# SSM head decay path: heads taken two at a time, decay moved to the scalar engine, dt folded into x, skip and cross-chunk terms applied earlier, smaller DMA scratch

A Trainium2 kernel in Tile, reviewed for correctness before it was run.

## The reference

~~~python
import math
import jax, jax.numpy as jnp
from jax import lax
import numpy as np
D_MODEL = 2048
BATCH = 1
SEQ = 256
DEPTH = 2
N_MIXERS = 2
N_MLA_LAYERS = (DEPTH + 1) // 2
N_SSM_LAYERS = DEPTH // 2
D_FF = 4 * D_MODEL
RMS_EPS = 1e-6
MLA_HEADS = 16
QK_NOPE_DIM = 128
QK_ROPE_DIM = 64
QK_HEAD_DIM = QK_NOPE_DIM + QK_ROPE_DIM
V_HEAD_DIM = 128
Q_LORA_RANK = 512
KV_LORA_RANK = 512
MLA_IN_DIM = Q_LORA_RANK + KV_LORA_RANK + QK_ROPE_DIM
ROPE_THETA = 10000.0
Q_BLOCK = 128
SSM_EXPAND = 2
SSM_D_INNER = SSM_EXPAND * D_MODEL
SSM_HEAD_DIM = 64
SSM_HEADS = SSM_D_INNER // SSM_HEAD_DIM
SSM_GROUPS = 8
SSM_HEADS_PER_GROUP = SSM_HEADS // SSM_GROUPS
SSM_STATE = 128
SSM_CONV_WIDTH = 4
SSM_CHUNK = 256
SSM_CONV_DIM = SSM_D_INNER + 2 * SSM_GROUPS * SSM_STATE
SSM_IN_DIM = SSM_D_INNER + SSM_CONV_DIM + SSM_HEADS
kernel_name = "hybrid_mla_mamba2_sqrelu_trunk"
def rms_norm(x, g):
    xf = x.astype(jnp.float32)
    y = xf * lax.rsqrt(jnp.mean(xf * xf, axis=-1, keepdims=True) + RMS_EPS)
    return (y * g.astype(jnp.float32)).astype(x.dtype)
def rope_tables(positions):
    inv_freq = ROPE_THETA ** (-jnp.arange(0, QK_ROPE_DIM, 2, dtype=jnp.float32) / QK_ROPE_DIM)
    ang = positions.astype(jnp.float32)[..., None] * inv_freq
    return jnp.cos(ang), jnp.sin(ang)
def apply_rope(x, cos, sin):
    x1, x2 = jnp.split(x, 2, axis=-1)
    c = cos[:, :, None, :].astype(x.dtype)
    s = sin[:, :, None, :].astype(x.dtype)
    return jnp.concatenate([x1 * c - x2 * s, x2 * c + x1 * s], axis=-1)
def causal_block_attention(q, k, v):
    B, S, H, Dq = q.shape
    n_blk = S // Q_BLOCK
    scale = Dq ** -0.5
    q_blocks = q.reshape(B, n_blk, Q_BLOCK, H, Dq).transpose(1, 0, 2, 3, 4)
    k_pos = jnp.arange(S)
    def one_block(args):
        blk_idx, q_blk = args
        s = jnp.einsum('bqhd,bkhd->bhqk', q_blk, k, preferred_element_type=jnp.float32) * scale
        q_pos = blk_idx * Q_BLOCK + jnp.arange(Q_BLOCK)
        mask = k_pos[None, :] <= q_pos[:, None]
        p = jax.nn.softmax(jnp.where(mask, s, -jnp.inf), axis=-1).astype(v.dtype)
        return jnp.einsum('bhqk,bkhd->bqhd', p, v)
    o = lax.map(one_block, (jnp.arange(n_blk), q_blocks))
    return o.transpose(1, 0, 2, 3, 4).reshape(B, S, H, v.shape[-1])
def mla_mixer(h, cos, sin, w_in, q_norm_g, w_uq, kv_norm_g, w_ukv, qn_g, kn_g, w_o):
    B, S, _ = h.shape
    a = h @ w_in
    c_q, c_kv, k_rope = jnp.split(a, [Q_LORA_RANK, Q_LORA_RANK + KV_LORA_RANK], axis=-1)
    q = (rms_norm(c_q, q_norm_g) @ w_uq).reshape(B, S, MLA_HEADS, QK_HEAD_DIM)
    kv = (rms_norm(c_kv, kv_norm_g) @ w_ukv).reshape(B, S, MLA_HEADS, QK_NOPE_DIM + V_HEAD_DIM)
    k_nope, v = jnp.split(kv, [QK_NOPE_DIM], axis=-1)
    k_rope = jnp.broadcast_to(k_rope[:, :, None, :], (B, S, MLA_HEADS, QK_ROPE_DIM))
    k = jnp.concatenate([k_nope, k_rope], axis=-1)
    q = rms_norm(q, qn_g)
    k = rms_norm(k, kn_g)
    q = jnp.concatenate([q[..., :QK_NOPE_DIM], apply_rope(q[..., QK_NOPE_DIM:], cos, sin)], axis=-1)
    k = jnp.concatenate([k[..., :QK_NOPE_DIM], apply_rope(k[..., QK_NOPE_DIM:], cos, sin)], axis=-1)
    o = causal_block_attention(q, k, v)
    return o.reshape(B, S, MLA_HEADS * V_HEAD_DIM) @ w_o
def causal_depthwise_conv(x, w, b):
    C = x.shape[-1]
    out = lax.conv_general_dilated(
        x, w[:, None, :], window_strides=(1,), padding=[(SSM_CONV_WIDTH - 1, 0)],
        dimension_numbers=('NWC', 'WIO', 'NWC'), feature_group_count=C)
    return out + b
def ssd_chunked_scan(x, dt, a, b, c):
    B, S, G, HG, P = x.shape
    N = b.shape[-1]
    L = math.gcd(S, SSM_CHUNK)
    nc = S // L
    xdt = x.astype(jnp.float32) * dt[..., None]
    log_a = dt * a
    def to_chunks(t):
        return t.reshape((B, nc, L) + t.shape[2:]).swapaxes(0, 1)
    xs = (to_chunks(xdt), to_chunks(log_a),
          to_chunks(b.astype(jnp.float32)), to_chunks(c.astype(jnp.float32)))
    tril = jnp.tril(jnp.ones((L, L), dtype=bool))
    def chunk_step(state, inp):
        x_c, la_c, b_c, c_c = inp
        cum = jnp.cumsum(la_c, axis=1)
        diff = cum[:, :, None] - cum[:, None, :]
        decay = jnp.exp(jnp.where(tril[None, :, :, None, None], diff, -jnp.inf))
        cb = jnp.einsum('blgn,bsgn->blsg', c_c, b_c)
        y_diag = jnp.einsum('blsgh,bsghp->blghp', cb[..., None] * decay, x_c)
        y_off = jnp.einsum('blgn,bghpn->blghp', c_c, state) * jnp.exp(cum)[..., None]
        decay_to_end = jnp.exp(cum[:, -1:] - cum)
        new_state = state * jnp.exp(cum[:, -1])[..., None, None] + jnp.einsum(
            'blgn,blghp->bghpn', b_c, x_c * decay_to_end[..., None])
        return new_state, y_diag + y_off
    state0 = jnp.zeros((B, G, HG, P, N), jnp.float32)
    _, ys = lax.scan(chunk_step, state0, xs)
    return ys.swapaxes(0, 1).reshape(B, S, G, HG, P)
def ssm_mixer(h, w_in, conv_w, conv_b, dt_bias, a_log, d_skip, norm_g, w_out):
    B, S, _ = h.shape
    zxbcdt = h @ w_in
    z, xbc, dt = jnp.split(zxbcdt, [SSM_D_INNER, SSM_D_INNER + SSM_CONV_DIM], axis=-1)
    xbc = jax.nn.silu(causal_depthwise_conv(xbc, conv_w, conv_b))
    xs, b_in, c_in = jnp.split(xbc, [SSM_D_INNER, SSM_D_INNER + SSM_GROUPS * SSM_STATE], axis=-1)
    xs = xs.reshape(B, S, SSM_GROUPS, SSM_HEADS_PER_GROUP, SSM_HEAD_DIM)
    b_in = b_in.reshape(B, S, SSM_GROUPS, SSM_STATE)
    c_in = c_in.reshape(B, S, SSM_GROUPS, SSM_STATE)
    dt = jax.nn.softplus(dt.astype(jnp.float32) + dt_bias.astype(jnp.float32))
    dt = dt.reshape(B, S, SSM_GROUPS, SSM_HEADS_PER_GROUP)
    a = -jnp.exp(a_log.astype(jnp.float32)).reshape(SSM_GROUPS, SSM_HEADS_PER_GROUP)
    y = ssd_chunked_scan(xs, dt, a, b_in, c_in)
    y = y + d_skip.astype(jnp.float32).reshape(SSM_GROUPS, SSM_HEADS_PER_GROUP)[..., None] * xs.astype(jnp.float32)
    y = y.reshape(B, S, SSM_D_INNER) * jax.nn.silu(z.astype(jnp.float32))
    y = y.reshape(B, S, SSM_GROUPS, SSM_D_INNER // SSM_GROUPS)
    y = y * lax.rsqrt(jnp.mean(y * y, axis=-1, keepdims=True) + RMS_EPS)
    y = (y.reshape(B, S, SSM_D_INNER) * norm_g.astype(jnp.float32)).astype(h.dtype)
    return y @ w_out
def squared_relu_mlp(h, w_in, w_out):
    u = jax.nn.relu(h @ w_in)
    return (u * u) @ w_out
def setup_inputs(seed: int = 0) -> dict:
    key = jax.random.key(seed)
    ks = jax.random.split(key, 24)
    f32 = jnp.float32
    res_scale = (2 * DEPTH) ** -0.5
    def w(k, shape, fan_in, scale=1.0):
        return jax.random.normal(k, shape, f32) * (scale * fan_in ** -0.5)
    def gain(k, shape):
        return 1.0 + 0.02 * jax.random.normal(k, shape, f32)
    NA, NB = N_MLA_LAYERS, N_SSM_LAYERS
    x = jax.random.normal(ks[0], (BATCH, SEQ, D_MODEL), f32)
    offset = jax.random.randint(ks[1], (BATCH, 1), 0, 4096, dtype=jnp.int32)
    positions = offset + jnp.arange(SEQ, dtype=jnp.int32)[None, :]
    dt0 = jnp.exp(jax.random.uniform(ks[17], (NB, SSM_HEADS), f32,
                                     minval=math.log(1e-3), maxval=math.log(1e-1)))
    return {
        "x": x,
        "positions": positions,
        "mix_norm_g": gain(ks[2], (DEPTH, D_MODEL)),
        "mlp_norm_g": gain(ks[3], (DEPTH, D_MODEL)),
        "mlp_w_in": w(ks[4], (DEPTH, D_MODEL, D_FF), D_MODEL),
        "mlp_w_out": w(ks[5], (DEPTH, D_FF, D_MODEL), D_FF, res_scale),
        "mla_w_in": w(ks[6], (NA, D_MODEL, MLA_IN_DIM), D_MODEL),
        "mla_q_norm_g": gain(ks[7], (NA, Q_LORA_RANK)),
        "mla_w_uq": w(ks[8], (NA, Q_LORA_RANK, MLA_HEADS * QK_HEAD_DIM), Q_LORA_RANK),
        "mla_kv_norm_g": gain(ks[9], (NA, KV_LORA_RANK)),
        "mla_w_ukv": w(ks[10], (NA, KV_LORA_RANK, MLA_HEADS * (QK_NOPE_DIM + V_HEAD_DIM)), KV_LORA_RANK),
        "mla_qk_norm_q": gain(ks[11], (NA, QK_HEAD_DIM)),
        "mla_qk_norm_k": gain(ks[12], (NA, QK_HEAD_DIM)),
        "mla_w_o": w(ks[13], (NA, MLA_HEADS * V_HEAD_DIM, D_MODEL), MLA_HEADS * V_HEAD_DIM, res_scale),
        "ssm_w_in": w(ks[14], (NB, D_MODEL, SSM_IN_DIM), D_MODEL),
        "ssm_conv_w": w(ks[15], (NB, SSM_CONV_WIDTH, SSM_CONV_DIM), SSM_CONV_WIDTH),
        "ssm_conv_b": 0.02 * jax.random.normal(ks[16], (NB, SSM_CONV_DIM), f32),
        "ssm_dt_bias": dt0 + jnp.log(-jnp.expm1(-dt0)),
        "ssm_a_log": jnp.log(jax.random.uniform(ks[18], (NB, SSM_HEADS), f32, minval=1.0, maxval=16.0)),
        "ssm_d": gain(ks[19], (NB, SSM_HEADS)),
        "ssm_norm_g": gain(ks[20], (NB, SSM_D_INNER)),
        "ssm_w_out": w(ks[21], (NB, SSM_D_INNER, D_MODEL), SSM_D_INNER, res_scale),
    }
def reference(x, positions, mix_norm_g, mlp_norm_g, mlp_w_in, mlp_w_out,
              mla_w_in, mla_q_norm_g, mla_w_uq, mla_kv_norm_g, mla_w_ukv,
              mla_qk_norm_q, mla_qk_norm_k, mla_w_o,
              ssm_w_in, ssm_conv_w, ssm_conv_b, ssm_dt_bias, ssm_a_log, ssm_d,
              ssm_norm_g, ssm_w_out):
    cos, sin = rope_tables(positions)
    for i in range(DEPTH):
        h = rms_norm(x, mix_norm_g[i])
        j = i // N_MIXERS
        if i % N_MIXERS == 0:
            mix = mla_mixer(h, cos, sin, mla_w_in[j], mla_q_norm_g[j], mla_w_uq[j],
                            mla_kv_norm_g[j], mla_w_ukv[j], mla_qk_norm_q[j],
                            mla_qk_norm_k[j], mla_w_o[j])
        else:
            mix = ssm_mixer(h, ssm_w_in[j], ssm_conv_w[j], ssm_conv_b[j], ssm_dt_bias[j],
                            ssm_a_log[j], ssm_d[j], ssm_norm_g[j], ssm_w_out[j])
        x = x + mix
        h = rms_norm(x, mlp_norm_g[i])
        x = x + squared_relu_mlp(h, mlp_w_in[i], mlp_w_out[i])
    return x
_drawn_inputs = setup_inputs
def setup_inputs(seed=0):
    import zlib
    import numpy as np
    out = dict(_drawn_inputs(seed))
    spreads = {}
    factors = {'mix_norm_g': 4.522,
     'mlp_norm_g': 3.376,
     'mla_q_norm_g': 8.0,
     'mla_kv_norm_g': 8.0,
     'mla_qk_norm_q': 8.0,
     'mla_qk_norm_k': 8.0,
     'ssm_conv_b': 27.01,
     'ssm_d': 64.0,
     'ssm_norm_g': 47.015}
    for name, (base, spread) in spreads.items():
        noise = np.random.default_rng([zlib.crc32(name.encode()), seed]).standard_normal(out[name].shape)
        drawn = base * np.exp(spread * noise) if base else spread * noise
        out[name] = __import__('jax').numpy.asarray(drawn.astype(out[name].dtype))
    for name, factor in factors.items():
        out[name] = (out[name] * factor).astype(out[name].dtype)
    return out
~~~

## The kernel before

This version passed the check below.

Parts that the change does not touch are left out, as marked.

~~~python
import math
from contextlib import ExitStack
import numpy as np
import concourse.bacc as bacc
import concourse.bass as bass
import concourse.tile as tile
from concourse import bass_utils, mybir
F32 = mybir.dt.float32
F32R = mybir.dt.float32r
I32 = mybir.dt.int32
AF = mybir.ActivationFunctionType
ALU = mybir.AluOpType
AX = mybir.AxisListType
PSUM = bass.MemoryType.PSUM
P = 128
S = 256
D = 2048
FF = 8192
EPS = 1e-6
HEADS = 16
UNITS = 8
HD = 192
GROUPS = 8
SCALE = HD ** -0.5
NEG = -1.0e30
LEAST = -3.0e38
MAGIC = 12582912.0
C_ID, C_G0, C_GQ, C_GK, C_MQ, C_TRI, C_SEL = 0, 128, 144, 336, 528, 656, 784
C_INV, C_DTB, C_ALOG, C_CW, C_CB, C_END = 848, 880, 944, 1008, 1200, 1248
# ... lines 30 to 46 left out
class Flow:
# ... lines 48 to 52 left out
    def fetch(self, ld, cuts=None, beside=None):
        n = ld.src.shape[-1]
        ld.tile = self.pools[ld.pool].tile([P, 1024], F32, tag=ld.pool, name=f"w{ld.pool}{self.loaded}")
# ... lines 56 to 64 left out
    def halves(self, raw, n, step=None):
        nc = self.nc
        h = self.pools["wh"].tile([P, 1024], F32R, tag="wh", name=f"wh{self.done}")
        lo = self.pools["wl"].tile([P, 1024], F32R, tag="wl", name=f"wl{self.done}")
# ... lines 69 to 73 left out
    def narrow_halves(self, raw):
        nc = self.nc
        out = []
        for q, p in enumerate(("wh", "wl")):
            t = self.pools[p].tile([P, 1024], F32R, tag=p, name=f"{p}{self.done}")
# ... lines 79 to 157 left out
class Trunk:
    def __init__(self, tc, ctx, d, out):
        self.tc, self.nc, self.d, self.out = tc, tc.nc, d, out
        nc = self.nc
        pool = lambda name, bufs, **kw: ctx.enter_context(tc.tile_pool(name=name, bufs=bufs, **kw))
# ... lines 163 to 176 left out
    def banks(self, ctx, *sizes):
        pools = [ctx.enter_context(self.tc.tile_pool(name=name, bufs=n, space=PSUM, reuse_waits="tile"))
                 for name, n in zip(("acc", "sm", "yp"), sizes)]
        self.acc, self.sm, self.yp = pools * 3 if len(pools) == 1 else pools
    def ps(self, pool, name):
        return pool.tile([P, 512], F32, tag=pool.name, name=self.name(name))
    def later(self, n, fn):
        self.queue.append([n, fn])
    def tick(self):
# ... lines 186 to 197 left out
    def stat(self, n):
        return self.st.tile([P, 16], F32, tag="st", name=self.name("st"))[:, :n]
    def scratch(self):
        return self.s2.tile([P, 512], F32, tag="s2", name=self.name("s2"))
    def acc_tile(self):
        return self.ps(self.acc, "acc")
    def bank(self, wide=True):
        if wide == "acc":
            return self.acc_tile()
# ... lines 207 to 210 left out
    def ktile(self, pool, dt=F32R):
        return pool.tile([P, 4, 256], dt, tag=pool.name, name=self.name(pool.name))
    def rsqrt(self, ssq, n, width, eps=EPS, scale=None):
        nc = self.nc
        v, r = self.stat(n), self.stat(n)
        nc.vector.tensor_scalar(v, ssq, 1.0 / width, eps, ALU.mult, ALU.add)
        nc.gpsimd.tensor_tensor(r, v, self.mhalf[:, :n], ALU.pow)
        return r
    def square_sum(self, src, acc, scale=1.0):
        n = src.shape[-1]
        junk = self.scratch()
        self.nc.scalar.activation(junk[:, :n], src, AF.Square, scale=scale, accum_out=acc)
    def split_out(self, h, lo, src):
        self.nc.scalar.activation(h, src, AF.Copy)
        self.nc.vector.tensor_tensor(lo, src, h.bitcast(F32), ALU.subtract)
    def transposes(self, src, h, lo, t, wide=True):
        sl = slice(t * P, (t + 1) * P)
        self.transposed(src, h[:, :, sl], lo[:, :, sl], wide)
    def transposed(self, src, h, lo, wide=True):
        b = self.bank(wide)
        for j in range(4):
            self.nc.tensor.transpose(b[:, j * P:(j + 1) * P], src[:, j * P:(j + 1) * P], self.ident)
        self.split_out(h, lo, b.rearrange("p (k n) -> p k n", k=4))
    def block(self, keys, lhs, n=512, accs=None, first=True, last=True, mid=()):
        nc = self.nc
        if accs is None:
# ... lines 237 to 273 left out
    def from_tiles(self, tiles, off=0):
# ... lines 275 to 278 left out
        return lhs
    def boundary_begin(self, gain, by_tile=False):
        self.nx = {} if by_tile else [None] * 4
        self.by_tile = by_tile
        self.nx_ssq = self.stat(8)
        self.nx_gain = gain
    def gain_tile(self, src):
        t = self.gb.tile([P, 512], F32, tag="gb", name=self.name("gb"))
        self.nc.sync.dma_start(t, src)
        return t
    def finalize(self, nb, accs, wide=True):
        nc = self.nc
        g = self.gain_tile(self.nx_gain[nb])
# ... lines 292 to 325 left out
    def start(self, seq):
        nc, d = self.nc, self.d
        self.flow = Flow(nc, self.wp, seq, (6, 3))
        cst = self.c.tile([P, C_END], F32, name="cst")
        self.cst = cst
        self.ident = cst[:, C_ID:C_ID + P]
        self.mhalf = self.c.tile([P, 16], F32, name="mhalf")
        warm = self.s2.tile([P, 512], F32R, tag="s2", name="warm")
# ... lines 334 to 349 left out
        self.pos = self.c.tile([P, 2], I32, name="pos")
        self.x = [[self.res.tile([P, 512], F32, name=f"x{t}{n}") for n in range(4)] for t in range(2)]
        self.rs_pool = [self.c.tile([P, 4], F32, name=f"rs{i}") for i in range(2)]
# ... lines 353 to 384 left out
    def mlp(self, layer, gain):
        with ExitStack() as ctx:
            self.banks(ctx, 4, 2, 2)
            mp = ctx.enter_context(self.tc.tile_pool(name="mlp", bufs=1, reuse_waits="tile"))
            for name, n in (("rx", 4), ("ry", 1)):
                self.flow.pools[name] = ctx.enter_context(self.tc.tile_pool(name=name, bufs=n, reuse_waits="tile"))
            self.flow.ahead = (4, 3)
            self.mlp_body(mp, layer, gain)
    def combinations(self, mp, xa):
        nc = self.nc
        f, S = {}, {}
        def whole(i, t):
            pool = "rx" if len(f) < 3 else "ry"
            f[i, t] = self.flow.pools[pool].tile([P, 1024], F32, tag=pool, name=self.name("xf"))
# ... lines 399 to 401 left out
        def put(name, src, pool):
            S[name] = [(self.ktile(self.xtp).rearrange("p a b -> p (a b)") if pool is None else
                        pool.tile([P, 1024], F32R, name=self.name("s" + name))).rearrange("p (k n) -> p k n", n=P)
# ... lines 405 to 423 left out
    def mlp_body(self, mp, layer, gain):
# ... lines 425 to 457 left out
        def pair_of_banks(pool):
            return [pool.tile([P, 512], F32, tag=pool.name, name=self.name(pool.name)) for _ in range(2)]
# ... lines 460 to 502 left out
        for tok in tokens:
            key = (tok[0], layer) + tok[1:]
            if tok[0] == "s":
# ... lines 506 to 509 left out
                if count.setdefault(name, 0) % 4 == 0:
                    pool = self.sm if name == "N7" else self.acc
                    bank[name] = pool.tile([P, 512], F32, tag=pool.name, name=self.name("st"))
# ... lines 513 to 571 left out
    def rope_tables(self, mp):
        nc = self.nc
        self.cc = mp.tile([P, 4, 64], F32, name="cc")
        self.ss = mp.tile([P, 4, 64], F32, name="ss")
        posf = self.stat(2)
        nc.vector.tensor_copy(posf, self.pos)
        ang = mp.tile([P, 2, 2, 32], F32, name="ang")
        inv = self.cst[:, C_INV:C_INV + 32]
        raw = mp.tile([P, 2, 32], F32, name="angr")
        for t in range(2):
            nc.vector.tensor_scalar(raw[:, t], inv, posf[:, t:t + 1], None, ALU.mult)
        hi = mp.tile([P, 2, 32], F32R, name="angh")
# ... lines 584 to 587 left out
        tot = mp.tile([P, 128], F32, name="angs")
        pr = mp.tile([P, 128], F32, name="angp")
        rd = mp.tile([P, 128], F32, name="angq")
# ... lines 591 to 610 left out
    def rope_trig(self, mp, f, pr):
# ... lines 612 to 614 left out
        with self.tc.issue_after(self.flow.last.ins):
            nc.scalar.activation(sn, f, AF.Sin, scale=2 * math.pi)
            nc.scalar.activation(cs, f, AF.Sin, scale=math.pi)
        nc.vector.tensor_tensor(cs, cs, cs, ALU.mult)
        nc.vector.tensor_scalar(cs, cs, -2.0, 1.0, ALU.mult, ALU.add)
        sn3 = sn.rearrange("p (t f) -> p t f", t=2)
        cs3 = cs.rearrange("p (t f) -> p t f", t=2)
        for h in range(2):
            cv = self.cc.rearrange("p (t h) f -> p t h f", t=2)[:, :, h, :]
            sv = self.ss.rearrange("p (t h) f -> p t h f", t=2)[:, :, h, :]
            nc.gpsimd.tensor_copy(cv[:, :, 0:32], cs3)
            nc.gpsimd.tensor_copy(cv[:, :, 32:64], cs3)
            nc.gpsimd.tensor_copy(sv[:, :, 32:64], sn3)
            nc.gpsimd.tensor_scalar(sv[:, :, 0:32], sn3, -1.0, None, ALU.mult)
    def rope(self, mp, x):
        nc = self.nc
        m = x.shape[2]
        cc, ss = (v.rearrange("p (t h) f -> p t h f", t=2)[:, :, 0:m] for v in (self.cc, self.ss))
        a = mp.tile([P, 4, 64], F32, tag="ropea", name=self.name("ra"), bufs=1).rearrange("p (t h) f -> p t h f", t=2)[:, :, 0:m]
        b = mp.tile([P, 4, 64], F32, tag="ropeb", name=self.name("rb"), bufs=1).rearrange("p (t h) f -> p t h f", t=2)[:, :, 0:m]
        nc.gpsimd.tensor_tensor(a, x, cc, ALU.mult)
        nc.gpsimd.tensor_tensor(b[:, :, :, 0:32], x[:, :, :, 32:64], ss[:, :, :, 0:32], ALU.mult)
        nc.gpsimd.tensor_tensor(b[:, :, :, 32:64], x[:, :, :, 0:32], ss[:, :, :, 32:64], ALU.mult)
        nc.gpsimd.tensor_tensor(x, a, b, ALU.add)
    def latent(self, accs, gain, tiles):
        nc = self.nc
        ssq = self.stat(2)
        for t in range(2):
            self.square_sum(accs[t], ssq[:, t:t + 1], scale=self.rs[t])
        r = self.rsqrt(ssq, 2, 512)
        r2 = self.stat(2)
        nc.vector.tensor_tensor(r2, r, self.rs_pool[(self.phase - 1) % 2][:, 0:2], ALU.mult)
        g = self.gain_tile(gain)
        fns = []
        for t in range(2):
            cn = self.scratch()
            nc.vector.scalar_tensor_tensor(cn, accs[t], r2[:, t:t + 1], g, ALU.mult, ALU.mult)
            fns.append(lambda t=t, cn=cn: self.transposes(cn, tiles[0], tiles[1], t))
        return fns
    def mla(self, gain):
        nc, d = self.nc, self.d
        with ExitStack() as ctx:
            mp = ctx.enter_context(self.tc.tile_pool(name="mla", bufs=1, reuse_waits="tile"))
            self.mla_body(mp, gain)
    def mla_body(self, mp, gain):
        nc, d = self.nc, self.d
        cq = [mp.tile([P, 4, 256], F32R, name=f"cq{i}") for i in range(2)]
        ckv = [mp.tile([P, 4, 256], F32R, name=f"ckv{i}") for i in range(2)]
        mask = mp.tile([P, 384], F32, name="mask")
        def setup():
            nc.gpsimd.memset(mask[:, P:256], 0.0)
            for o in (0, 256):
                nc.scalar.activation(mask[:, o:o + P], self.cst[:, C_MQ:C_MQ + P], AF.Copy)
            self.rope_tables(mp)
        self.later(2, setup)
        xT = self.from_tiles(self.xT)
        accs = self.block([("ain", "c", q) for q in range(4)], xT)
        for fn in self.latent(accs, d["kvg"], ckv):
            self.later(3, fn)
        accs = self.block([("ain", "q", q) for q in range(4)], xT)
        lat = self.latent(accs, d["qg"], cq)
        kro = mp.tile([P, 2, 64], F32, name="kro")
        krss = mp.tile([P, 4], F32, name="krss")
        kraw = mp.tile([P, 2, 64], F32, name="kraw")
# ... lines 679 to 689 left out
        U = [dict() for _ in range(UNITS)]
# ... lines 691 to 699 left out
        def q_norm(u):
            accs, r = U[u]["q"], U[u]["qr"]
            qn = mp.tile([P, 2, 2 * HD], F32, tag="qn", name=f"qn{u}", bufs=2)
# ... lines 703 to 710 left out
        def s0kv(u, mid=()):
            accs = self.block([("ukv", u)], ckvT, mid=mid)
            v = mp.tile([P, 2, 2, P], F32, tag="v", name=f"v{u}", bufs=3)
# ... lines 714 to 718 left out
            for t in range(2):
                nc.scalar.activation(v[:, t].rearrange("p h f -> p (h f)"), accs[t][:, 256:512], AF.Copy)
            U[u]["kv"], U[u]["kr"], U[u]["v"] = accs, self.rsqrt(tot, 4, HD), v
        def k_norm(u):
            accs, r = U[u]["kv"], U[u]["kr"]
            kn = mp.tile([P, 2, 2 * HD], F32, tag="kn", name=f"kn{u}", bufs=2)
            for t in range(2):
                for h in range(2):
                    rc = r[:, 2 * t + h:2 * t + h + 1]
                    nc.vector.scalar_tensor_tensor(kn[:, t, h * P:(h + 1) * P], accs[t][:, h * P:(h + 1) * P], rc, gk[:, 0:P],
                                                   ALU.mult, ALU.mult)
                    nc.scalar.activation(kn[:, t, 256 + h * 64:320 + h * 64], kro[:, t], AF.Copy, scale=rc)
            U[u]["kn"] = kn
        def s1(u, name):
            src = U[u][name + "n"]
            dst = self.ktile(self.xtp, F32)
            if name == "q":
                nc.gpsimd.memset(dst[64:128, 2], 0.0)
                nc.gpsimd.memset(dst[0:64, 3], 0.0)
            for i in range(2):
                b = self.bank()
                parts = 2 - i
                for j in range(parts):
                    for t in range(2):
                        o = j * 256 + t * P
                        k = (2 * i + j) * P
                        nc.tensor.transpose(b[:, o:o + P], src[:, t, k:k + P], self.ident)
                v = b[:, :parts * 256].rearrange("p (k n) -> p k n", k=parts)
                if i and name == "q":
                    for h in range(2):
                        r = slice(64 * h, 64 * h + 64)
                        nc.scalar.activation(dst[r, 2 + h], b[r, 0:256], AF.Copy)
                elif (i == 0) == (name == "q"):
                    nc.vector.tensor_copy(dst[:, 2 * i:2 * i + parts], v)
                else:
                    nc.scalar.activation(dst[:, 2 * i:2 * i + parts], v, AF.Copy)
            U[u][name + "T"] = dst
        def s2(u):
# ... lines 757 to 760 left out
            for h in range(2):
# ... lines 762 to 764 left out
                for o, n in ((0, P), (P, 256)):
                    nc.tensor.matmul(b[:, o:o + n], q0[:, o:o + P], k0[:, :n], start=True, stop=False)
                    nc.tensor.matmul(b[:, o:o + n], q1[:, o:o + P], k1[:, :n], start=False, stop=True)
                for i, (a, z) in enumerate(spans):
                    j = 2 * h + i
# ... lines 770 to 772 left out
                for i, (a, z) in enumerate(spans):
                    j = 2 * h + i
                    v = p[:, h * 384 + a:h * 384 + z]
                    nc.scalar.activation(v, v, AF.Exp, bias=nm[:, j:j + 1], scale=SCALE, accum_out=sm[:, j:j + 1])
                nc.vector.reciprocal(rc[:, 2 * h:2 * h + 2], sm[:, 2 * h:2 * h + 2])
                for i, (a, z) in enumerate(spans):
# ... lines 779 to 782 left out
        def s3(u):
            p = U[u]["p"]
            pT = self.ktile(self.xtp, F32).rearrange("p a b -> p (a b)")
            for h in range(2):
                b = self.bank()
                for i in range(3):
                    nc.tensor.transpose(b[:, i * P:(i + 1) * P], p[:, h * 384 + i * P:h * 384 + (i + 1) * P], self.ident)
                if h == 0:
                    nc.vector.tensor_copy(pT[:, 0:384], b[:, 0:384])
                else:
                    nc.scalar.activation(pT[:, 384:768], b[:, 0:384], AF.Copy)
            U[u]["pT"] = pT
        def s4(u):
            pT, v = U[u]["pT"], U[u]["v"]
            b = self.bank()
            for h in range(2):
                o = h * 256
                nc.tensor.matmul(b[:, o:o + 256], v[:, 0, h], pT[:, h * 384:h * 384 + 256], start=True, stop=False)
                nc.tensor.matmul(b[:, o + P:o + 256], v[:, 1, h], pT[:, h * 384 + 256:h * 384 + 384], start=False, stop=True)
            h, lo = oT[u // 2]
            k = (u % 2) * 2
# ... lines 804 to 809 left out
        s0kv(0, lat)
        self.rope(mp, kro.unsqueeze(2))
        s0q(0)
        q_stats(0)
# ... lines 814 to 820 left out
        for u in range(UNITS):
# ... lines 822 to 828 left out
            elif u == UNITS - 2:
                a0 = wob(0, 0)
            else:
                wob(0, 2, a0)
            if u == 0:
# ... lines 834 to 838 left out
            elif u == UNITS - 2:
                wob(0, 1, a0)
            else:
                self.boundary_begin(gain, True)
                a1 = wob(1, 0)
            s3(u)
# ... lines 845 to 855 left out
        self.boundary_end()
    def ssm(self, gain):
        with ExitStack() as ctx:
            self.banks(ctx, 4, 2, 2)
            sp = ctx.enter_context(self.tc.tile_pool(name="ssm", bufs=1, reuse_waits="tile"))
            dp = ctx.enter_context(self.tc.tile_pool(name="cum", bufs=1, space=bass.MemoryType.DRAM))
            self.ssm_body(sp, dp, gain)
    def ssm_body(self, sp, dp, gain):
        nc, d, cst = self.nc, self.d, self.cst
        xT = self.from_tiles(self.xT)
        rs, rsh = self.rs, self.rsh
        rs2 = self.rs_pool[(self.phase - 1) % 2][:, 0:2]
        tri = sp.tile([P, 256], F32, name="tri")
        aneg = sp.tile([P, 64], F32, name="aneg")
        dt = sp.tile([P, 2, 64], F32, name="dt")
        ncum = sp.tile([P, 2, 64], F32, name="ncum")
        edge = sp.tile([P, 2, 64], F32, name="edge")
        cumD = dp.tile([64, S], F32, name="cumD")
        cb = [None] * GROUPS
        fm = {}
        xg = [None] * GROUPS
        yps = {}
        early = [True]
        hq, ready, gated = [], set(), set()
        far = [None] * GROUPS
        def setup():
            nc.vector.tensor_copy(tri[:, 0:P], cst[:, C_TRI:C_TRI + P])
            nc.gpsimd.memset(tri[:, P:256], 1.0)
            nc.scalar.activation(aneg, cst[:, C_ALOG:C_ALOG + 64], AF.Exp)
        self.later(0, setup)
        def conv(ev, ct, dst, lag, after):
            def half(j):
                b = self.bank(early[0])
                for k in range(2):
                    for t in range(2):
                        o = k * 256 + t * P
                        nc.tensor.transpose(b[:, o:o + P], ev[t][:, (2 * j + k) * P:(2 * j + k + 1) * P], self.ident)
                a = self.scratch()
                for k in range(2):
                    c = ct + 2 * j + k
                    wc = lambda i: cst[:, C_CW + 4 * c + i:C_CW + 4 * c + i + 1]
                    s, o = b[:, k * 256:(k + 1) * 256], a[:, k * 256:(k + 1) * 256]
                    nc.scalar.activation(o, s, AF.Identity, bias=cst[:, C_CB + c:C_CB + c + 1], scale=wc(3))
                    for i in (2, 1, 0):
                        m = 3 - i
                        nc.vector.scalar_tensor_tensor(o[:, m:256], s[:, 0:256 - m], wc(i), o[:, m:256], ALU.mult, ALU.add)
                th = self.scratch()
                nc.scalar.activation(th, a, AF.Tanh, scale=0.5)
                nc.vector.scalar_tensor_tensor(dst(j), th, 1.0, a, ALU.add, ALU.mult)
            self.later(lag, lambda: half(0))
            self.later(lag + 1, lambda: half(1))
            if after:
                self.later(lag + 5, after)
        def evac(accs):
            ev = []
            for t in range(2):
                e = self.scratch()
                nc.scalar.activation(e, accs[t], AF.Copy, scale=rs[t])
                ev.append(e)
            return ev
        def bc_block(name, i):
            accs = self.block([("si", name, i, q) for q in range(4)], xT)
            t = self.ktile(self.k4, F32)
            fm[name, i] = t
            conv(evac(accs), (32 if name == "B" else 40) + 4 * i,
                 lambda j: t[:, 2 * j:2 * j + 2].rearrange("p a b -> p (a b)"), 0, None)
        def dt_block():
            self.narrow_block(("si", "dt", 0, 0), self.xT, dt_chain)
        def dt_chain(b):
            v, e, s, z, q = (sp.tile([P, 2, 64], F32, name=f"dt{i}") for i in range(5))
# ... lines 926 to 928 left out
            nc.scalar.activation(e, v, AF.Abs)
            nc.scalar.activation(e, e, AF.Exp, scale=-1.0)
            nc.vector.tensor_scalar(s, e, 2.0, None, ALU.add)
            nc.vector.reciprocal(s, s)
            nc.vector.tensor_tensor(s, s, e, ALU.mult)
            nc.vector.tensor_tensor(z, s, s, ALU.mult)
            nc.vector.tensor_scalar(q, z, 1.0 / 17, None, ALU.mult)
            for c in (15, 13, 11, 9, 7, 5, 3):
                nc.vector.scalar_tensor_tensor(q, q, 1.0 / c, z, ALU.add, ALU.mult)
            nc.vector.scalar_tensor_tensor(q, q, 1.0, s, ALU.add, ALU.mult)
            nc.vector.tensor_scalar(v, v, 0.0, None, ALU.max)
            nc.vector.scalar_tensor_tensor(dt, q, 2.0, v, ALU.mult, ALU.add)
            la = sp.tile([P, 2, 64], F32, name="la")
            for t in range(2):
                nc.vector.scalar_tensor_tensor(la[:, t], dt[:, t], -1.0, aneg, ALU.mult, ALU.mult)
            cum = sp.tile([64, S], F32, name="cum")
            def cums():
                b = self.bank(False)
                nc.tensor.matmul(b[:64, 0:256], la[:, 0], tri, start=True, stop=False)
                nc.tensor.matmul(b[:64, P:256], la[:, 1], tri[:, 0:P], start=False, stop=True)
                nc.scalar.activation(cum, b[:64, 0:256], AF.Copy)
                nc.scalar.dma_start(cumD, cum)
                self.later(0, back)
            def back():
                b = self.bank(False)
                for t in range(2):
                    nc.tensor.transpose(b[:, t * 64:(t + 1) * 64], cum[:, t * P:(t + 1) * P], self.ident[:64, :64])
                nc.tensor.matmul(b[:, 128:192], tri[:, P:256], la[:, 0], start=True, stop=True)
                nc.vector.tensor_scalar(ncum.rearrange("p t h -> p (t h)"), b[:, 0:128], -1.0, None, ALU.mult)
                for t in range(2):
                    nc.vector.tensor_tensor(edge[:, t], b[:, 128:192], ncum[:, t], ALU.add)
                nc.scalar.activation(edge[:, 0], edge[:, 0], AF.Exp)
                nc.scalar.activation(edge[:, 1], edge[:, 1], AF.Exp, scale=-1.0)
                nc.vector.tensor_tensor(edge[:, 0], edge[:, 0], dt[:, 0], ALU.mult)
                nc.vector.tensor_scalar(edge[:, 1], edge[:, 1], 2.0, None, ALU.mult)
            self.later(2, cums)
        def cb_group(g):
            B, C = fm["B", g // 4][:, g % 4], fm["C", g // 4][:, g % 4]
            b = self.bank(early[0])
            nc.tensor.matmul(b[:, 0:256], B[:, 0:P], C, start=True, stop=True)
            nc.tensor.matmul(b[:, 256:384], B[:, P:256], C[:, P:256], start=True, stop=True)
            t = sp.tile([P, 384], F32, name=f"cb{g}")
            for o in (0, 256):
                nc.vector.scalar_tensor_tensor(t[:, o:o + P], b[:, o:o + P], 0.125, tri[:, 0:P], ALU.mult, ALU.mult)
            nc.scalar.activation(t[:, P:256], b[:, P:256], AF.Copy, scale=0.125)
            cb[g] = t
        def x_block(g):
            accs = self.block([("si", "x", g, q) for q in range(4)], xT)
            ev = evac(accs)
            fmx = [None, None]
            def dst(j):
                fmx[j] = self.scratch()
                return fmx[j]
            def back():
                xg[g] = []
                for t in range(2):
                    b = self.bank(False)
                    for k in range(4):
                        o = (k % 2) * 256 + t * P
                        nc.tensor.transpose(b[:, k * P:(k + 1) * P], fmx[k // 2][:, o:o + P], self.ident)
                    x = sp.tile([P, 512], F32, tag="xtm", name=f"xtm{g}_{t}", bufs=6)
                    nc.scalar.activation(x, b, AF.Copy)
                    xg[g].append(x)
                dg = self.gain_tile(d["dsk"][g])
                for i in range(8):
                    hq.append((g, i, dg))
                heads_of = lambda v: v.rearrange("p (h f) -> p h f", h=8)
                spread = lambda v: v[:, 8 * g:8 * g + 8].unsqueeze(2).to_broadcast([P, 8, 64])
                xw = self.scratch()
                nc.gpsimd.tensor_tensor(heads_of(xw), heads_of(xg[g][0]), spread(edge[:, 0]), ALU.mult)
                def across():
                    b = self.bank(False)
                    nc.tensor.matmul(b, cb[g][:, P:256], xw, start=True, stop=True)
                    far[g] = sp.tile([P, 512], F32, tag="far", name=f"far{g}", bufs=2)
                    nc.vector.tensor_tensor(heads_of(far[g]), heads_of(b), spread(edge[:, 1]), ALU.mult)
                self.later(1, across)
            conv(ev, 4 * g, dst, 0, back)
        def pump():
            for _ in range(2 if len(hq) > HEAD_BACKLOG else 1):
                if hq:
                    g, i, dg = hq.pop(0)
                    head(g, i, dg)
                    if i == 7:
                        break
        def head(g, i, dg):
            h = 8 * g + i
            cm = sp.tile([P, S], F32, tag="cm", name=f"cm{h}", bufs=4)
            nc.sync.dma_start(cm, cumD[h:h + 1].to_broadcast([P, S]))
            m = sp.tile([P, 256], F32, tag="mt", name=f"mt{h}", bufs=6)
            half = lambda t: m[:, t * P:(t + 1) * P]
            for t in range(2):
                nc.vector.tensor_scalar(half(t), cm[:, t * P:(t + 1) * P], ncum[:, t, h:h + 1], 0.0, ALU.add, ALU.min)
            nc.scalar.activation(m, m, AF.Exp)
            for t in range(2):
                nc.vector.scalar_tensor_tensor(half(t), half(t), dt[:, t, h:h + 1], cb[g][:, 256 * t:256 * t + P],
                                               ALU.mult, ALU.mult)
            def product():
                if i == 0:
                    yps[g] = [self.yp.tile([P, 512], F32, tag="yp", name=f"y{g}_{t}") for t in range(2)]
                y = yps[g]
                o = slice(i * 64, (i + 1) * 64)
                for t in range(2):
                    nc.tensor.matmul(y[t][:, o], half(t), xg[g][t][:, o], start=True, stop=True)
                if i == 7:
                    for t in range(2):
                        x = xg[g][t]
                        nc.gpsimd.tensor_tensor(x, x, dg, ALU.mult)
                        if t:
                            nc.gpsimd.tensor_tensor(x, x, far[g], ALU.add)
                        nc.vector.scalar_tensor_tensor(x, x, 0.5, y[t], ALU.mult, ALU.add)
                    ready.add(g)
            self.later(1, product)
        yT = [None] * GROUPS
        def z_block(g):
            accs = self.block([("si", "z", g, q) for q in range(4)], xT)
            ng = self.gain_tile(d["sng"][g])
            ssq = self.stat(2)
            ws = []
            for t in range(2):
                w = self.scratch()
                nc.scalar.activation(w, accs[t], AF.Tanh, scale=rsh[t])
                nc.vector.scalar_tensor_tensor(w, w, 1.0, accs[t], ALU.add, ALU.mult)
                ws.append(w)
            yT[g] = (self.ktile(self.k4), self.ktile(self.k4))
            def gate():
                if g not in ready:
                    self.later(0, gate)
                    return
                for t in range(2):
                    x = xg[g][t]
                    nc.gpsimd.tensor_tensor(x, ws[t], x, ALU.mult)
                    self.square_sum(x, ssq[:, t:t + 1], scale=rs[t])
                rr = self.rsqrt(ssq, 2, 512, 4 * EPS)
                r = self.stat(2)
                nc.vector.tensor_tensor(r, rr, rs2, ALU.mult)
                for t in range(2):
                    nc.vector.scalar_tensor_tensor(ws[t], xg[g][t], r[:, t:t + 1], ng, ALU.mult, ALU.mult)
                    self.later(0, lambda t=t: self.transposes(ws[t], yT[g][0], yT[g][1], t, False))
                self.later(0, lambda: gated.add(g))
            self.later(1, gate)
        def o_block(i, nb):
            assert 2 * i in gated and 2 * i + 1 in gated
            return self.block([("so", 2 * i + q, nb) for q in range(2)], self.from_tiles(yT[2 * i:2 * i + 2]))
        bc_block("B", 0)
# ... lines 1073 to 1075 left out
        bc_block("C", 1)
        for g in range(GROUPS):
            self.later(2 + g % 2 + 4 * (g // 2), lambda g=g: cb_group(g))
        self.pump = pump
        for step in SSM_ORDER:
            kind, i = step[0], int(step[1])
            if step == "x2":
                early[0] = False
            if kind == "x":
                x_block(i)
            elif kind == "z":
                z_block(i)
            elif i < 3:
                for nb in range(4) if len(step) == 2 else ((0, 1) if step[2] == "a" else (2, 3)):
                    self.add_residual(nb, o_block(i, nb))
            else:
                self.boundary_begin(gain, True)
                for pair in ((0, 1), (2, 3)):
                    accs = {}
                    for nb in pair:
                        accs[nb] = self.block([("so", 6, nb)], self.from_tiles(yT[6:8]), last=False)
                    for nb in pair:
                        self.block([("so", 7, nb)], self.from_tiles(yT[7:8]), accs=accs[nb], first=False)
                        self.finalize(nb, accs[nb], False)
                self.boundary_end()
X_AT = (1, 2, 3, 3)
HEAD_BACKLOG = 4
SSM_ORDER = ["x0", "x1", "x2", "z0", "x3", "z1", "x4", "z2", "o0", "x5", "z3", "x6", "z4", "o1",
             "x7", "z5", "z6", "o2a", "z7", "o2b", "o3"]
B12 = "raw"
WARM = 7
LATE5 = ()
TR = (10, 8, 7, 7, 5)
TR_GAP = 4
PAUSE = 2.7
def merged(p, blocks):
    main = [(n, d) for d in range(4) for n in ("M1", "N7", "N5", "N6") if n != "N5" or d not in LATE5]
    late = [(n, d) for d in range(4) for n in ("N5", "N4") if n == "N4" or d in LATE5]
    second = [(n, d) for d in range(4) for n in ("M2",)] + [("N3", d) for d in range(4)]
    units = [(b, o) for b, n in blocks for o in range(n)]
    vector = {"M1": 1.22, "N4": 1.22, "M2": 1.22, "N3": 1.22}
    pe = 28 * 1.36 + 2.72 * len(units) + 16 * 0.11
    ve = (40 - len(LATE5)) * 1.22 + 1.22 * len(units) + 1.37 * len(blocks) + 11 * 0.68
    t = work = 0.0
    rest, done, out = -9.0, {}, []
    def ready(n, d):
        if n in ("N4", "N5"):
            return t >= done.get(("N6", d), 1e9) + 12 or (n, d) in main
        if n == "M2":
            return t >= done.get(("M1", 3), 1e9) + 7
        if n == "N3":
            return t >= max(done.get((q, 3), 1e9) for q in ("N5", "N6")) + 7
        return True
    while main or late or second or units:
        op = next((q for q in (late, main, second) if q and ready(*q[0])), None)
        filler = t >= rest and len(units) > (4 if p == 7 and op else 0)
        if filler and (op is None or work > t * ve / pe - 2):
            b, o = units.pop(0)
            out.append(b + (o,))
            t, work = t + 2.72, work + 1.22
            if not units or units[0][0] != b:
                rest, work = t + (PAUSE if b[0] == "o" else 10), work + 1.37
        else:
            if op is None:
                op = late or second
            n, d = op.pop(0)
            out.append(("s", p, n, d))
            t, work = t + 1.36, work + (1.22 if n == "N5" and d in LATE5 else vector.get(n, 2.44))
            done[n, d] = t
            if n in ("N5", "N6") and d == 3 and {("N5", 3), ("N6", 3)} <= set(done):
                work += 2.73
            elif d == 3 and n in ("N4", "M2", "N3"):
                work += 0.68
    return out
def plan():
    out = [("c", 0, 0, o) for o in range(8)]
    for p in range(1, 8):
        first = [(("o", p - 2, 3), 4)] if p > 1 else [(("c", 0, 1), 8)]
        out += merged(p, first + [(("o", p - 1, nb), 4) for nb in range(4 if p == 7 else 3)])
    return out
def sequence(d):
    seq = []
    add = lambda *a: seq.append(classical(*a))
    for j, name in ((1, "c"), (0, "q")):
        for q in range(4):
# ... lines 1161 to 1174 left out
    def mlp(i):
        mi, mo = d[f"mi{i}"], d[f"mo{i}"]
        unit = [seven(i, p, mi) for p in range(8)]
        for tok in plan():
            if tok[0] == "s":
                seq.append(lambda flow, t=tok: [unit[t[1]](flow, *t[2:])])
            else:
                kind, p, j, o = tok
                src = mi[o // 2, 2 * p + j] if kind == "c" else mo[2 * p + o // 2, j]
                seq.append(part((kind, i) + tok[1:], src[:, (o % 2) * 1024:(o % 2) * 1024 + 1024]))
        for nb in range(4):
            for q in range(2):
# ... lines 1187 to 1190 left out
    si("B", 0)
    add(("si", "dt", 0, 0), d["sidt"], 16, 64)
    si("B", 1), si("C", 0), si("C", 1)
    so = lambda k, nb: add(("so", k, nb), d["so"][k, nb])
    for step in SSM_ORDER:
# ... lines 1196 to 1198 left out
        elif i < 3:
            for nb in range(4) if len(step) == 2 else ((0, 1) if step[2] == "a" else (2, 3)):
                so(2 * i, nb), so(2 * i + 1, nb)
        else:
            for pair in ((0, 1), (2, 3)):
                for k in (6, 7):
# ... lines 1205 to 1220 left out
def pieces(w, n=512):
    K, N = w.shape
# ... lines 1223 to 1227 left out
def kernel(x, positions, mix_norm_g, mlp_norm_g, mlp_w_in, mlp_w_out,
# ... lines 1229 to 1252 left out
    a["qg"] = rows(f(mla_q_norm_g)[0], 512)[0]
    a["kvg"] = rows(f(mla_kv_norm_g)[0], 512)[0]
    a["sng"] = rows(f(ssm_norm_g)[0], 512)
    a["dsk"] = rows(np.repeat(f(ssm_d)[0], 64), 512)
    one = np.ones((P, P), np.float32)
    upper = np.triu(one, 1)
    sel = np.concatenate([np.eye(64, dtype=np.float32)] * 2, 0)
    inv = (10000.0 ** (-np.arange(0, 64, 2, dtype=np.float64) / 64)).astype(np.float32)
    rep = lambda v: np.broadcast_to(f(v).reshape(1, -1), (P, f(v).size))
    cw = f(ssm_conv_w)[0].reshape(4, 48, P).transpose(2, 1, 0).reshape(P, 192)
    a["cst"] = np.ascontiguousarray(np.concatenate([
        np.eye(P, dtype=np.float32), f(mix_norm_g)[0].reshape(16, P).T, rep(f(mla_qk_norm_q)[0]), rep(f(mla_qk_norm_k)[0]),
        upper * np.float32(NEG), np.triu(one), sel, rep(inv), rep(f(ssm_dt_bias)[0]),
        rep(f(ssm_a_log)[0]), cw, f(ssm_conv_b)[0].reshape(48, P).T], axis=1, dtype=np.float32))
    assert a["cst"].shape[1] == C_END
    nc = bacc.Bacc("TRN2", target_bir_lowering=False, num_devices=1)
    d = {k: nc.dram_tensor(k, v.shape, I32 if k == "pos" else F32, kind="ExternalInput").ap() for k, v in a.items()}
    out = nc.dram_tensor("out", (S, D), F32, kind="ExternalOutput").ap()
    with tile.TileContext(nc) as tc:
        trunk(tc, d, out)
    res = bass_utils.run_bass_kernel_spmd(nc, [a], core_ids=[0])
    return res.results[0]["out"].reshape(1, S, D)
~~~

## The change

The change cuts the instruction count of the Mamba-2 diagonal-block work. One broadcast DMA now brings the cumulative log-decay of two heads. ScalarE forms exp(-relu(cum_s - cum_l)) with the per-partition cum as bias, and one VectorE multiply applies the scores to both heads. The dt factor moves out of the per-head matrix into a per-group `xd` tile, the skip gain and far-chunk term are folded into `xg` early, and the DMA scratch is reduced to make room.

~~~diff
--- before.py
+++ after.py
@@ -867,18 +867,17 @@
         rs2 = self.rs_pool[(self.phase - 1) % 2][:, 0:2]
         tri = sp.tile([P, 256], F32, name="tri")
         aneg = sp.tile([P, 64], F32, name="aneg")
         dt = sp.tile([P, 2, 64], F32, name="dt")
-        ncum = sp.tile([P, 2, 64], F32, name="ncum")
+        cumT = sp.tile([P, 2, 64], F32, name="cumT")
         edge = sp.tile([P, 2, 64], F32, name="edge")
-        cumD = dp.tile([64, S], F32, name="cumD")
+        cumD = dp.tile([32, 2 * S], F32, name="cumD")
         cb = [None] * GROUPS
         fm = {}
-        xg = [None] * GROUPS
+        xg, xd = [None] * GROUPS, [None] * GROUPS
         yps = {}
         early = [True]
         hq, ready, gated = [], set(), set()
-        far = [None] * GROUPS
         def setup():
             nc.vector.tensor_copy(tri[:, 0:P], cst[:, C_TRI:C_TRI + P])
             nc.gpsimd.memset(tri[:, P:256], 1.0)
             nc.scalar.activation(aneg, cst[:, C_ALOG:C_ALOG + 64], AF.Exp)
@@ -946,18 +945,18 @@
                 b = self.bank(False)
                 nc.tensor.matmul(b[:64, 0:256], la[:, 0], tri, start=True, stop=False)
                 nc.tensor.matmul(b[:64, P:256], la[:, 1], tri[:, 0:P], start=False, stop=True)
                 nc.scalar.activation(cum, b[:64, 0:256], AF.Copy)
-                nc.scalar.dma_start(cumD, cum)
+                nc.scalar.dma_start(cumD.rearrange("a (b s) -> (a b) s", b=2), cum)
                 self.later(0, back)
             def back():
                 b = self.bank(False)
                 for t in range(2):
                     nc.tensor.transpose(b[:, t * 64:(t + 1) * 64], cum[:, t * P:(t + 1) * P], self.ident[:64, :64])
                 nc.tensor.matmul(b[:, 128:192], tri[:, P:256], la[:, 0], start=True, stop=True)
-                nc.vector.tensor_scalar(ncum.rearrange("p t h -> p (t h)"), b[:, 0:128], -1.0, None, ALU.mult)
+                nc.vector.tensor_copy(cumT.rearrange("p t h -> p (t h)"), b[:, 0:128])
                 for t in range(2):
-                    nc.vector.tensor_tensor(edge[:, t], b[:, 128:192], ncum[:, t], ALU.add)
+                    nc.vector.tensor_tensor(edge[:, t], b[:, 128:192], cumT[:, t], ALU.subtract)
                 nc.scalar.activation(edge[:, 0], edge[:, 0], AF.Exp)
                 nc.scalar.activation(edge[:, 1], edge[:, 1], AF.Exp, scale=-1.0)
                 nc.vector.tensor_tensor(edge[:, 0], edge[:, 0], dt[:, 0], ALU.mult)
                 nc.vector.tensor_scalar(edge[:, 1], edge[:, 1], 2.0, None, ALU.mult)
@@ -966,12 +965,12 @@
             B, C = fm["B", g // 4][:, g % 4], fm["C", g // 4][:, g % 4]
             b = self.bank(early[0])
             nc.tensor.matmul(b[:, 0:256], B[:, 0:P], C, start=True, stop=True)
             nc.tensor.matmul(b[:, 256:384], B[:, P:256], C[:, P:256], start=True, stop=True)
-            t = sp.tile([P, 384], F32, name=f"cb{g}")
-            for o in (0, 256):
-                nc.vector.scalar_tensor_tensor(t[:, o:o + P], b[:, o:o + P], 0.125, tri[:, 0:P], ALU.mult, ALU.mult)
-            nc.scalar.activation(t[:, P:256], b[:, P:256], AF.Copy, scale=0.125)
+            t = sp.tile([P, 3, P], F32, name=f"cb{g}")
+            for i in range(2):
+                nc.vector.scalar_tensor_tensor(t[:, i], b[:, 2 * i * P:2 * i * P + P], 0.125, tri[:, 0:P], ALU.mult, ALU.mult)
+            nc.scalar.activation(t[:, 2], b[:, P:256], AF.Copy, scale=0.125)
             cb[g] = t
         def x_block(g):
             accs = self.block([("si", "x", g, q) for q in range(4)], xT)
             ev = evac(accs)
@@ -979,65 +978,66 @@
             def dst(j):
                 fmx[j] = self.scratch()
                 return fmx[j]
             def back():
-                xg[g] = []
+                xg[g], xd[g] = [], []
+                heads_of = lambda v: v.rearrange("p (h f) -> p h f", h=8)
+                spread = lambda v: v[:, 8 * g:8 * g + 8].unsqueeze(2).to_broadcast([P, 8, 64])
+                dg = self.gain_tile(d["dsk"][g])
                 for t in range(2):
                     b = self.bank(False)
                     for k in range(4):
                         o = (k % 2) * 256 + t * P
                         nc.tensor.transpose(b[:, k * P:(k + 1) * P], fmx[k // 2][:, o:o + P], self.ident)
                     x = sp.tile([P, 512], F32, tag="xtm", name=f"xtm{g}_{t}", bufs=6)
                     nc.scalar.activation(x, b, AF.Copy)
                     xg[g].append(x)
-                dg = self.gain_tile(d["dsk"][g])
-                for i in range(8):
-                    hq.append((g, i, dg))
-                heads_of = lambda v: v.rearrange("p (h f) -> p h f", h=8)
-                spread = lambda v: v[:, 8 * g:8 * g + 8].unsqueeze(2).to_broadcast([P, 8, 64])
+                    w = sp.tile([P, 512], F32, tag="xd", name=f"xd{g}_{t}", bufs=4)
+                    nc.vector.tensor_tensor(heads_of(w), heads_of(x), spread(dt[:, t]), ALU.mult)
+                    xd[g].append(w)
+                for i in range(0, 8, 2):
+                    hq.append((g, i))
                 xw = self.scratch()
                 nc.gpsimd.tensor_tensor(heads_of(xw), heads_of(xg[g][0]), spread(edge[:, 0]), ALU.mult)
+                for t in range(2):
+                    nc.gpsimd.tensor_tensor(xg[g][t], xg[g][t], dg, ALU.mult)
                 def across():
                     b = self.bank(False)
-                    nc.tensor.matmul(b, cb[g][:, P:256], xw, start=True, stop=True)
-                    far[g] = sp.tile([P, 512], F32, tag="far", name=f"far{g}", bufs=2)
-                    nc.vector.tensor_tensor(heads_of(far[g]), heads_of(b), spread(edge[:, 1]), ALU.mult)
+                    nc.tensor.matmul(b, cb[g][:, 2], xw, start=True, stop=True)
+                    far = self.scratch()
+                    nc.vector.tensor_tensor(heads_of(far), heads_of(b), spread(edge[:, 1]), ALU.mult)
+                    nc.gpsimd.tensor_tensor(xg[g][1], xg[g][1], far, ALU.add)
                 self.later(1, across)
             conv(ev, 4 * g, dst, 0, back)
+        turns = [0]
         def pump():
-            for _ in range(2 if len(hq) > HEAD_BACKLOG else 1):
-                if hq:
-                    g, i, dg = hq.pop(0)
-                    head(g, i, dg)
-                    if i == 7:
-                        break
-        def head(g, i, dg):
+            turns[0] += 1
+            if hq and (len(hq) > HEAD_BACKLOG or turns[0] % 2):
+                heads(*hq.pop(0))
+        def heads(g, i):
             h = 8 * g + i
-            cm = sp.tile([P, S], F32, tag="cm", name=f"cm{h}", bufs=4)
-            nc.sync.dma_start(cm, cumD[h:h + 1].to_broadcast([P, S]))
-            m = sp.tile([P, 256], F32, tag="mt", name=f"mt{h}", bufs=6)
-            half = lambda t: m[:, t * P:(t + 1) * P]
-            for t in range(2):
-                nc.vector.tensor_scalar(half(t), cm[:, t * P:(t + 1) * P], ncum[:, t, h:h + 1], 0.0, ALU.add, ALU.min)
-            nc.scalar.activation(m, m, AF.Exp)
-            for t in range(2):
-                nc.vector.scalar_tensor_tensor(half(t), half(t), dt[:, t, h:h + 1], cb[g][:, 256 * t:256 * t + P],
-                                               ALU.mult, ALU.mult)
+            m = sp.tile([P, 2, 2, P], F32, tag="cm", name=f"cm{h}", bufs=4)
+            nc.sync.dma_start(m.rearrange("p a t n -> p (a t n)"), cumD[h // 2:h // 2 + 1].to_broadcast([P, 2 * S]))
+            for k in range(2):
+                for t in range(2):
+                    nc.scalar.activation(m[:, k, t], m[:, k, t], AF.Relu, bias=cumT[:, t, h + k:h + k + 1], scale=-1.0)
+            nc.scalar.activation(m, m, AF.Exp, scale=-1.0)
+            v = m.rearrange("p a t n -> p a (t n)")
+            scores = cb[g][:, 0:2].rearrange("p t n -> p (t n)").unsqueeze(1).to_broadcast([P, 2, 2 * P])
+            nc.vector.tensor_tensor(v, v, scores, ALU.mult)
             def product():
                 if i == 0:
-                    yps[g] = [self.yp.tile([P, 512], F32, tag="yp", name=f"y{g}_{t}") for t in range(2)]
+                    yps[g] = [self.ps(self.yp, "y") for t in range(2)]
                 y = yps[g]
-                o = slice(i * 64, (i + 1) * 64)
-                for t in range(2):
-                    nc.tensor.matmul(y[t][:, o], half(t), xg[g][t][:, o], start=True, stop=True)
-                if i == 7:
+                for k in range(2):
+                    o = slice((i + k) * 64, (i + k + 1) * 64)
+                    for t in range(2):
+                        nc.tensor.matmul(y[t][:, o], m[:, k, t], xd[g][t][:, o], start=True, stop=True)
+                if i == 6:
                     for t in range(2):
                         x = xg[g][t]
-                        nc.gpsimd.tensor_tensor(x, x, dg, ALU.mult)
-                        if t:
-                            nc.gpsimd.tensor_tensor(x, x, far[g], ALU.add)
                         nc.vector.scalar_tensor_tensor(x, x, 0.5, y[t], ALU.mult, ALU.add)
-                    ready.add(g)
+                    self.later(0, lambda: ready.add(g))
             self.later(1, product)
         yT = [None] * GROUPS
         def z_block(g):
             accs = self.block([("si", "z", g, q) for q in range(4)], xT)
@@ -1098,9 +1098,9 @@
                         self.block([("so", 7, nb)], self.from_tiles(yT[7:8]), accs=accs[nb], first=False)
                         self.finalize(nb, accs[nb], False)
                 self.boundary_end()
 X_AT = (1, 2, 3, 3)
-HEAD_BACKLOG = 4
+HEAD_BACKLOG = 2
 SSM_ORDER = ["x0", "x1", "x2", "z0", "x3", "z1", "x4", "z2", "o0", "x5", "z3", "x6", "z4", "o1",
              "x7", "z5", "z6", "o2a", "z7", "o2b", "o3"]
 B12 = "raw"
 WARM = 7
@@ -1264,9 +1264,9 @@
         np.eye(P, dtype=np.float32), f(mix_norm_g)[0].reshape(16, P).T, rep(f(mla_qk_norm_q)[0]), rep(f(mla_qk_norm_k)[0]),
         upper * np.float32(NEG), np.triu(one), sel, rep(inv), rep(f(ssm_dt_bias)[0]),
         rep(f(ssm_a_log)[0]), cw, f(ssm_conv_b)[0].reshape(48, P).T], axis=1, dtype=np.float32))
     assert a["cst"].shape[1] == C_END
-    nc = bacc.Bacc("TRN2", target_bir_lowering=False, num_devices=1)
+    nc = bacc.Bacc("TRN2", target_bir_lowering=False, num_devices=1, dynamic_dma_scratch_size=4096)
     d = {k: nc.dram_tensor(k, v.shape, I32 if k == "pos" else F32, kind="ExternalInput").ap() for k, v in a.items()}
     out = nc.dram_tensor("out", (S, D), F32, kind="ExternalOutput").ap()
     with tile.TileContext(nc) as tc:
         trunk(tc, d, out)
~~~

## The check

The check is the build for the chip, then a run in the instruction-level simulator with its race detector on. The run must end, and the outputs must be finite and agree with the reference within bounds. The ways it can end:

A. it passes
B. a data race: two accesses to the same memory (SBUF, PSUM or DRAM) that nothing orders, a PSUM bank conflict among them
C. a semaphore race: a wait that different increments can meet, or an increment or clear that is not ordered with a wait and can change what the wait sees
D. deadlock or hang: instructions wait on each other for ever, whether the build finds the cycle, the simulator stops, or the run times out
E. NaN or inf turns up in an output or on the way
F. wrong values: finite, but they differ from the reference by more than the check allows
G. a read of memory that was never written or still holds another tile's data, or an access out of bounds
H. the build refuses the kernel: no space, an operand or instruction that the hardware rules do not allow, or a check of the builder such as low-precision accumulation
I. the chip stops the program with an error

## The review, before the run

**Decay algebra.** The old code computed `min(cum_l - cum_s, 0)` and then Exp. The new code computes `AF.Relu, bias=cumT[:, t, h + k:h + k + 1], scale=-1.0`, which is relu(cum_s - cum_l), and then `AF.Exp, scale=-1.0`. The two are identical, and no exponent is positive. Masked entries become exp(0)=1 times a score that `tri` has already zeroed. `edge` is now `b - cumT`, the same value as `b + ncum`.

**cumD layout.** `cumD.rearrange("a (b s) -> (a b) s", b=2)` merges strides 512 and 256 into 64 rows of 256. Row `h // 2`, with h even, therefore holds heads h and h+1. In `m`, offset a*256 + t*128 + n is head h+a at l = t*128+n, which matches `m[:, k, t]`. The DMA write covers the whole DRAM tile before any row is read, and Tile orders the two.

**Scores.** `b[:, 2 * i * P:2 * i * P + P]` gives columns 0:128 and 256:384, the two diagonal blocks. Slot 2 takes 128:256. All of `[P, 3, P]` is written. The first two slots are contiguous, so the merge and the stride-0 broadcast to `[P, 2, 256]` are legal.

**dt and scale factors.** dt is indexed by source position s. That is the partition of both `m` and `xd`, so moving it is exact. x, B and C are each doubled. 0.125·4·2 gives 1 for the diagonal. The far term carries `edge[:, 1]`·2 and the final 0.5.

**In-place `xg`, the order that matters most.** `xd` and `xw` read x before `nc.gpsimd.tensor_tensor(xg[g][t], xg[g][t], dg, ALU.mult)` in code order, so Tile makes the multiply wait. `far` must be added before the last product halves x. `across` is queued by `self.later(1, across)`. The pump takes at most one pair per tick, so pair i=6 leaves no earlier than three ticks after `back`, and its product is later still. `across` comes first.

**Slots.** The doubtful one is `xd`, with 4 buffers for two groups. The tick body is not shown, so four ticks per four-key block is an assumption. Under it, backs for x0, x1, x2, x3 fall at about ticks 10, 14, 18 and 26. Pair (0,6) is popped near 14 with its product by 16, and (1,6) near 18 with its product by 20. Each precedes the back that needs the slot.
- `cm`: a pair lives about two ticks and there are four buffers.
- `far` moves to `s2`. It is read by the very next instruction, and `xw`'s last reader precedes it, so live scratch does not grow.
- `xtm` keeps six buffers. The gate for g-3 is traced before the back for g.
- `gb` is held for less time than before.
- `yp` keeps the same tag and two banks, and groups stay in FIFO order.

**`ready` and the asserts.** `self.later(0, lambda: ready.add(g))` costs one tick. The new pump rate matches the old one: two heads per tick above four queued heads, otherwise one. Group 7: back at about 74, last product about 81, ready about 82, while its gate first runs near 86. For `o2a`, group 5 is ready near 58 and gated by about 75, before the block starts at 76.

**PSUM.** Each y matmul is a single start/stop write to its own columns, so cleared accumulation bits hurt nothing. VectorE and ScalarE both read the `cb_group` bank as before, and Tile serialises them.

**Space.** Old `far`+`cm`+`mt` was 4+4+6 = 14 KiB per partition. New `cm`+`xd` is 8+8 = 16 KiB. `dynamic_dma_scratch_size=4096` gives back about 12 KiB, given the 16 KiB carveout in the Trainium skill's "SBUF — State Buffer" page. The visible DMAs are issued from sync and scalar. That skill's "DMA: Bandwidth & Descriptors" page says HWDGE has no SBUF descriptor ring, so they do not need the scratch.

**Least trusted place.** The new constructor argument, together with any GpSimd-issued DMA in lines not shown. Next is the tick arithmetic behind the `gated` assert and the `xd` slots.

A 0.82, B 0.02, C 0.01, D 0.04, E 0.01, F 0.03, G 0.02, H 0.05, I 0.00

Forecast: A

## The result

The version passed the check. It also gave the right result on a Trainium2 chip.

## Which parts matter

Each of these was run through the same check:

- the change without its part at lines 880 to 950 (from `far = [None] * GROUPS`) of the kernel before: passed the check

## Why

The version passed the check and gave the right result on the chip. Most of the explanation below comes from reading the code. The one run with a part left out touches only a small piece.

**Decay identity.** `AF.Relu, bias=cumT[:, t, h + k:h + k + 1], scale=-1.0` forms max(cum_s - cum_l, 0), with s on the partitions and l on the free axis. `nc.scalar.activation(m, m, AF.Exp, scale=-1.0)` then gives exp(min(cum_l - cum_s, 0)), which is what the old `ALU.add, ALU.min` and Exp produced. The exponent is never positive, so nothing overflows. The triangle in `cb[g]` zeroes the masked entries. The sign flip had to be carried everywhere: `ncum` became `cumT`, and the `edge` line changed from `ALU.add` to `ALU.subtract`. Leaving `ALU.add` there would have given cum_mid + cum in place of the difference. Not run.

**Scores.** The single multiply spans `cb[g][:, 0:2]` merged to 256 columns. That works only because slots 0 and 1 now hold the two diagonal blocks and slot 2 the far block. With the old column order, the second half would have picked up the off-diagonal block. Not run.

**In-place `xg`.** The new `xd` tile is written from `x`, and `xw` from `xg[g][0]`, before `nc.gpsimd.tensor_tensor(xg[g][t], xg[g][t], dg, ALU.mult)` in code order. Tile derives the write-after-read wait across VectorE and GpSimd from that order. With the multiply placed first, the skip gain would have entered the diagonal and far terms, and `ssm_d` is scaled by 64 in the inputs. Not run.

**`far` before the last product.** `across` adds `far` into `xg[g][1]`, and the last product computes `x, x, 0.5, y[t]`. If the product came first, `far` would miss the factor 0.5. `across` is queued by `self.later(1, across)`. The four pairs of the group enter `hq` in the same `back`, and `pump` pops at most one pair per call. The pair with i=6 is the fourth, and its product is delayed again by `self.later(1, product)`.

**Scale factors.** The tanh form doubles x, B and C. The diagonal gets 0.125·4·2 = 1. The far term has the extra 2 on `edge[:, 1]` and the final 0.5. The skip term has 2·0.5. Moving dt into `xd` is exact apart from rounding, because dt is indexed by source position, which is the contraction partition of the y matmul.

**cumD.** `cumD` is `[32, 2 * S]`, so row `h // 2` holds heads h and h+1. The run with the part from `far = [None] * GROUPS` to the DMA line left as before also passed. That variant keeps an unused list and writes `nc.scalar.dma_start(cumD, cum)` from a `[64, S]` tile into the `[32, 2 * S]` tile. So the rearranged view is not what correctness depends on here: the plain form passed too, consistent with both sides being walked in the same row-major order.

**Slots and space.** `xd` has 4 buffers for two tiles per group, so group g takes the slots of g-2. `cm`, `far` and `mt` took 14 KiB per partition, and the new `cm` and `xd` take 16. The pass shows that the build fitted this and that the slots never locked. It does not show how many ticks of margin `xd` has, since the tick code is left out, nor whether the build needs `dynamic_dma_scratch_size=4096`. No run without that argument is shown. Why `ready.add(g)` was delayed by a tick is also not settled.

## On a chip

A simulator pass leaves open how closely the chip's table-based Exp matches the simulated one; the Trainium skill's page "ScalarE: Activation LUTs" gives exp a generation budget of 400 ULP. For this version the chip run also gave the right result, so any such difference did not spoil the result on the inputs that were run; its size was not measured.

## The review in hindsight

The forecast of a pass was right. Two steps decided it. The first was the algebra: relu of the negated difference followed by Exp with scale -1 was shown equal to the old min form, and the factors of two in the diagonal and far terms were counted. The second was the order of the in-place updates of `xg`, where the review compared `self.later(1, across)` with one pair popped per tick and found `across` first.

The slot argument for `xd` and the `gated` assert rested on "four ticks per four-key block", which the review called an assumption. The pass agrees with the conclusion but does not confirm those tick numbers.

One small overreach: "`dynamic_dma_scratch_size=4096` gives back about 12 KiB" takes the argument as bytes per partition against a default of 16 KiB. The skill page gives the carveout, but nothing shown states the argument's unit or default.

## What to carry to other kernels

When a scaling moves from one factor of a product to another, or a tile starts to be updated in place earlier, list every reader of the old value and check that each one comes before the update in code order and that something, Tile here, makes the update wait for it. When a sign or layout changes, follow it to every consumer: here `ncum` to `cumT` reached the `edge` line, and the new block order in `cb` reached the broadcast multiply and the far matmul. For deferred pieces that touch the same tile, compare the latest step at which the piece that must come first can be emitted with the earliest step of the piece that must follow it.
